# A change to a kernel

A Trainium2 kernel in Tile. Each change is traced through the code before it is run; then its result is given, and at the end why.

## The inputs

From the reference program:

~~~python
D_MODEL = 1024
BATCH = 1
SEQ = 1024
DEPTH = 2
DEC_BATCH = 8
DEC_SEQ = 1
PAST_LEN = 1024
PAGE_SIZE = 128
N_MIXERS = 2
N_A = (DEPTH + 1) // 2
N_B = DEPTH // 2
D_RNN = D_MODEL
LRU_BLOCKS = 4
LRU_BW = D_RNN // LRU_BLOCKS
LRU_C = 8.0
CONV_W = 4
N_HEADS = 16
N_KV = 4
GROUP = N_HEADS // N_KV
HEAD_DIM = 64
Q_DIM = N_HEADS * HEAD_DIM
KV_DIM = N_KV * HEAD_DIM
QKV_DIM = Q_DIM + 2 * KV_DIM
WINDOW = 128
BLOCK = WINDOW
D_FF = 4 * D_MODEL
RMS_EPS = 1e-6
NEG_INF = -1e30
kernel_name = "hybrid_rglru_swa_sink_decoder_step"
_drawn_inputs = setup_inputs
def setup_inputs(seed: int = 0) -> dict:
    key = jax.random.key(seed)
    ks = jax.random.split(key, 24)
    f32 = jnp.float32
    w_buf = min(WINDOW, PAST_LEN)
    def nrm(k, shape, scale):
        return jax.random.normal(k, shape, f32) * scale
    u = jax.random.uniform(ks[15], (N_A, D_RNN), f32, minval=0.9, maxval=0.999)
    a_base = u ** (1.0 / LRU_C)
    lam = jnp.log(a_base) - jnp.log1p(-a_base)
    return {
        "x_prompt": nrm(ks[0], (BATCH, SEQ, D_MODEL), 1.0),
        "x_sample": nrm(ks[1], (DEC_BATCH, DEC_SEQ, D_MODEL), 1.0),
        "state_rglru_h": nrm(ks[2], (N_A, DEC_BATCH, D_RNN), 0.5),
        "state_rglru_conv": nrm(ks[3], (N_A, DEC_BATCH, CONV_W - 1, D_RNN), 1.0),
        "cache_swa_k": nrm(ks[4], (N_B, DEC_BATCH, w_buf, N_KV, HEAD_DIM), 1.0),
        "cache_swa_v": nrm(ks[5], (N_B, DEC_BATCH, w_buf, N_KV, HEAD_DIM), 1.0),
        "norm_mix_g": 1.0 + nrm(ks[6], (DEPTH, D_MODEL), 0.02),
        "norm_mlp_g": 1.0 + nrm(ks[7], (DEPTH, D_MODEL), 0.02),
        "lru_w_in": nrm(ks[8], (N_A, D_MODEL, 2 * D_RNN), D_MODEL ** -0.5),
        "lru_conv_w": nrm(ks[9], (N_A, CONV_W, D_RNN), CONV_W ** -0.5),
        "lru_conv_b": nrm(ks[10], (N_A, D_RNN), 0.01),
        "lru_w_a": nrm(ks[11], (N_A, LRU_BLOCKS, LRU_BW, LRU_BW), LRU_BW ** -0.5),
        "lru_b_a": nrm(ks[12], (N_A, D_RNN), 0.01),
        "lru_w_x": nrm(ks[13], (N_A, LRU_BLOCKS, LRU_BW, LRU_BW), LRU_BW ** -0.5),
        "lru_b_x": nrm(ks[14], (N_A, D_RNN), 0.01),
        "lru_lambda": lam,
        "lru_w_out": nrm(ks[16], (N_A, D_RNN, D_MODEL), D_RNN ** -0.5),
        "attn_w_qkv": nrm(ks[17], (N_B, D_MODEL, QKV_DIM), D_MODEL ** -0.5),
        "attn_q_norm": 1.0 + nrm(ks[18], (N_B, HEAD_DIM), 0.02),
        "attn_k_norm": 1.0 + nrm(ks[19], (N_B, HEAD_DIM), 0.02),
        "attn_sinks": nrm(ks[20], (N_B, N_HEADS), 0.5),
        "attn_w_out": nrm(ks[21], (N_B, Q_DIM, D_MODEL), Q_DIM ** -0.5),
        "mlp_w_up": nrm(ks[22], (DEPTH, D_MODEL, D_FF), D_MODEL ** -0.5),
        "mlp_w_down": nrm(ks[23], (DEPTH, D_FF, D_MODEL), 0.7 * D_FF ** -0.5),
    }
def setup_inputs(seed=0):
    import zlib
    import numpy as np
    out = dict(_drawn_inputs(seed))
    spreads = {}
    factors = {'norm_mlp_g': 2.911,
     'lru_b_a': 25.613,
     'lru_b_x': 8.0,
     'attn_q_norm': 45.392,
     'attn_k_norm': 7.856,
     'attn_sinks': 200.0}
    for name, (base, spread) in spreads.items():
        noise = np.random.default_rng([zlib.crc32(name.encode()), seed]).standard_normal(out[name].shape)
        drawn = base * np.exp(spread * noise) if base else spread * noise
        out[name] = __import__('jax').numpy.asarray(drawn.astype(out[name].dtype))
    for name, factor in factors.items():
        out[name] = (out[name] * factor).astype(out[name].dtype)
    return out
~~~

## The kernel

This version passes the check below. Parts that the changes do not touch are left out, as marked.

~~~python
import math
from contextlib import ExitStack
import numpy as np
import concourse.bass as bass
import concourse.tile as tile
from concourse import mybir
from concourse._compat import with_exitstack
F32 = mybir.dt.float32
F32R = mybir.dt.float32r
AF = mybir.ActivationFunctionType
ALU = mybir.AluOpType
PSUM = bass.MemoryType.PSUM
P = 128
D = 1024
M8 = D // P
SEQ = 1024
NS = 8
T = SEQ + NS
CH = T // 3
NCH = 3
DFF = 4096
NB = SEQ // P
HALF = T // 2
# ... lines 24 to 28 left out
RQ = 2 * P * 3
QT = T // 4
KCOLS = [slice(c * CH, (c + 1) * CH) for c in range(NCH)]
QCOLS = [slice(0, 3 * P), slice(3 * P, 6 * P), slice(6 * P, T)]
# ... lines 33 to 37 left out
VEC = {}
# ... lines 39 to 48 left out
C_DIST, C_ID, C_BLK = 0, 256, 384
# ... lines 50 to 53 left out
def trunk(ctx: ExitStack, tc: tile.TileContext, I, O):
    nc = tc.nc
    pe, act, dve, pool, sp = nc.tensor, nc.scalar, nc.vector, nc.gpsimd, nc.sync
    cp = ctx.enter_context(tc.tile_pool(name="cp", bufs=1))
    ap = ctx.enter_context(tc.tile_pool(name="ap", bufs=33))
    wp = ctx.enter_context(tc.tile_pool(name="wp", bufs=12))
    rp = ctx.enter_context(tc.tile_pool(name="rp", bufs=2))
    small = {}
    open_small = ctx.enter_context(ExitStack())
    psum = {}
    open_banks = ctx.enter_context(ExitStack())
# ... lines 65 to 70 stand in the diff
        open_small.close()
        small["kind"] = name[0]
        small["width"] = width
        small["pool"] = open_small.enter_context(tc.tile_pool(name=name, bufs=bufs, reuse_waits="tile"))
    swap_small("s0", 9)
    cnt = [0]
    def nm(s):
        cnt[0] += 1
        return f"{s}{cnt[0]}"
    def A(s="a"):
        return ap.tile([P, T], F32, tag="A", name=nm(s))
    def W(s="w"):
        return wp.tile([P, T], F32, tag="W", name=nm(s))
    def S(s="s", n=CH):
        t = small["pool"].tile([P, small["width"]], F32, tag="S", name=nm(s))
        return t if n == small["width"] else t[:, :n]
    BANKS = {"N": 1, "P": 3, "S": 2, "T": 1, "O": 1}
    ring = ["P", "P", "P", "S", "S", "T", "O"]
    turn = [0]
    def B(tag=None):
# ... lines 91 to 96 stand in the diff
    def quarters(x):
        return x.rearrange("p (b c) -> p b c", b=2)
    def inner(d):
        return quarters(d)[:, :, 0:QT]
    def r_(x):
        return x.bitcast(F32R)
    def cs(c):
        return c if isinstance(c, slice) else slice(c * CH, (c + 1) * CH)
# ... lines 105 to 110 left out
    ident = con[:, C_ID:C_ID + P]
    blk = con[:, C_BLK:C_BLK + P]
    distM = con[:, C_DIST:C_DIST + 256]
    def V(n, m=0):
        o, _ = VEC[n]
# ... lines 116 to 121 left out
    def fetch(n):
        while len(raws) < min(n, len(units)):
            name, j, src, _ = units[len(raws)]
# ... lines 125 to 127 left out
            if not direct:
                raws.append(small["pool"].tile([P, RQ], F32, tag="Q", name=nm("raw")))
            elif name[:2] == "ds" and j >= 2:
                raws.append(A("raw"))
            else:
                raws.append(rp.tile([P, D], F32, tag="R", name=nm("raw")))
            with ExitStack() as s:
                if name[:2] == "ds":
                    s.enter_context(tc.issue_after(last[("ds" if j else "dn") + name[2:]]))
                if name in ("k", "q") and j == 0:
                    s.enter_context(tc.issue_after(last["ds0"]))
                ins = sp.dma_start(raws[-1][:, 0:src.shape[1]], src).ins
                if j == 34 or name[:2] == "ds":
                    last[name] = ins
    def split_unit(raw, alloc, eng, parts=1):
        hi, lo = alloc("wh"), alloc("wl")
        for q in range(parts):
            sl = slice(q * D // parts, (q + 1) * D // parts)
            act.copy(r_(hi[:, sl]), raw[:, sl])
            eng.tensor_tensor(r_(lo[:, sl]), raw[:, sl], hi[:, sl], ALU.subtract)
        return hi, lo
    units = []
    loaded = {}
    def add_units(name, src, n, alloc=lambda j: W):
        for j in range(n):
            units.append((name, j, src[j], alloc(j)))
    for o in [("x", m) for m in range(4)] + LRU:
        if o[0] == "g":
            units.append(("gate", o[1], I["w_gate"][o[1]], W))
        elif o[0] in "xo":
            m = o[1] + (8 if o[0] == "x" else 0)
            units.append(("in", m, I["w_in"][m], W))
    add_units("wo0", I["w_out0"], 8, lambda j: W if j < 6 else A)
    for layer in range(2):
        add_units(f"up{layer}", I["w_up"][layer], 2 * NPAIR, lambda j: None)
        for b in range(4 * NCK):
            for j in range(2):
                units.append((f"dn{layer}", 2 * b + j, I[f"w_dn{layer}"][2 * b + j][:, 0:2 * P * len(CHUNKS[layer][b // 4])], None))
        add_units(f"ds{layer}", I[f"w_dn{layer}"][8 * NCK:], 2 * (NPAIR - NSP[layer]), lambda j: W)
        if layer == 0:
            for n, t in (("k", 0), ("q", 0), ("v", 0), ("v", 1), ("q", 1), ("q", 2), ("q", 3), ("k", 1),
                         ("q", 4), ("q", 5), ("q", 6), ("q", 7)):
                units.append((n, t, I["w_qkv"][{"q": 0, "k": 8, "v": 10}[n] + t], W))
            add_units("wo1", I["w_out1"], 8, lambda j: A if j in (2, 3) else W)
    index = {(n, j): k for k, (n, j, _, _) in enumerate(units)}
    nloaded = [0]
    def ensure(k):
        while nloaded[0] <= min(k, len(units) - 1):
            n, j, _, alloc = units[nloaded[0]]
# ... lines 177 to 182 left out
    def unit(n, j, ahead=2):
        k = index[(n, j)]
        for _ in range(ahead):
            if k + 1 < len(units) and units[k + 1][3] is not None:
                k += 1
        ensure(k)
        return loaded.pop((n, j))
# ... lines 190 to 202 stand in the diff
            pass
    def mm_group(*args, **kw):
        run(mm_steps(*args, **kw))
    def banks3(tag=None):
        return [B(tag)[:, :CH] for _ in range(NCH)]
    def proj(w, xs, **kw):
        for c in range(NCH):
            o = B()[:, :CH]
            mm_group([o], w, xs, [c], **kw)
            yield c, o
    last = {}
    def proj_many(ws, xs, evac, cols):
        for c in range(NCH):
            for i, w in enumerate(ws):
                sl = cols[i][c]
                o = B()[:, :sl.stop - sl.start]
                mm_group([o], w, xs, [sl])
                evac(i, c, o)
    def split_act_dve(hi, lo, src, sl, eng=dve):
        act.copy(r_(hi[:, sl]), src)
        eng.tensor_tensor(r_(lo[:, sl]), src, hi[:, sl], ALU.subtract)
    def block_sums(ps, s, w):
        hi, lo = S("shi"), S("slo")
        act.copy(r_(hi), s)
        dve.tensor_tensor(r_(lo), s, hi, ALU.subtract)
        pe.matmul(ps, lhsT=r_(w), rhs=r_(hi), start=True, stop=False)
        pe.matmul(ps, lhsT=r_(w), rhs=r_(lo), start=False, stop=True)
    class SumSq:
        def __init__(self, eng=dve):
            self.eng = eng
            self.last = None
            self.parts = []
        def add(self, x, m):
            s = S("sq")
            sq = act.activation(s, x, AF.Square).ins
            if m in (0, M8 - 1) or (m == M8 // 2 and self.eng is not dve):
                self.parts.append(s)
            else:
                eng = self.eng if m < M8 // 2 else dve
                self.last = eng.tensor_tensor(self.parts[-1], self.parts[-1], s, ALU.add).ins
            return sq, self.last
        def total(self, ps):
            s = self.parts[0]
            for x in self.parts[1:]:
                dve.tensor_tensor(s, s, x, ALU.add)
            block_sums(ps, s, ones)
    def rstd_m2(ps, out=None):
        r0, q = S("r0"), S("q")
        act.activation(q, ps, AF.Ln, bias=eps)
        act.activation(r0, q, AF.Exp, scale=-0.5)
        last["rstd"] = act.activation(q, r0, AF.Square).ins
        dve.scalar_tensor_tensor(q, ps, eps, q, ALU.add, ALU.mult)
        out = r0 if out is None else out
        dve.scalar_tensor_tensor(out, q, -3.0, r0, ALU.add, ALU.mult)
        return out
    def token_factors(ssq, out=None):
        ps = B("N")[:, :CH]
        with tc.high_priority():
            ssq.total(ps)
            return rstd_m2(ps, out)
    def norm_chunk(ssq, xs, gname, hs, c, engs=(dve, dve)):
        r = token_factors(ssq)
        for m in range(M8):
            t = S("t")
            dve.scalar_tensor_tensor(t, xs[m][:, cs(c)], V(gname, m), r, ALU.mult, ALU.mult)
            split_act_dve(hs[m][0], hs[m][1], t, cs(c), engs[m % 2])
    def pin_tables():
        tc.keep_in_program_order(act.preload_act_table_set("natural_log_exp_and_others"))
    def down_steps(w, srcs, xs, gname, hs, before=None, after=None, col=lambda m, k: k * P, early=0):
        for c in range(NCH):
            ssq = SumSq() if gname else None
            held = []
            if c == 0 and early:
                held = banks3("P")
                for m in range(3):
                    before(m, -1)
                    yield from mm_steps([held[m]], w(m), srcs, [c], col=lambda k: col(m, k), ks=range(early))
            for m in range(M8):
                if before:
                    before(m, c)
                o, ks = (held[m], range(early, M8)) if m < len(held) else (B("P" if held and m == 3 else None)[:, :CH], None)
                yield from mm_steps([o], w(m), srcs, [c], col=lambda k: col(m, k), ks=ks)
                dve.tensor_tensor(xs[m][:, cs(c)], o, xs[m][:, cs(c)], ALU.add)
                if after:
                    after(m, c)
                if gname:
                    with tc.high_priority():
                        ssq.add(xs[m][:, cs(c)], m)
            if gname:
                norm_chunk(ssq, xs, gname, hs, c)
    def entry_steps(w, srcs, xs, gname, r, spill, before, after, early=0):
        stats = []
        for c in range(NCH):
            ssq = SumSq()
            held = []
            if c == 0 and early:
# ... lines 299 to 301 left out
                for k in range(early):
                    for m in range(3):
                        yield from mm_steps([held[m]], w(m), srcs, [c], ks=(k,))
            for m in range(M8):
                if m == 4 and stats:
                    factors(stats.pop(), B("N"))
                before(m, c)
                o, ks = (held[m], range(early, M8)) if m < len(held) else (B("P" if held and m == 3 else None)[:, :CH], None)
                yield from mm_steps([o], w(m), srcs, [c], ks=ks)
                x, y = xs[m][:, cs(c)], S("y")
                dve.tensor_tensor(y, o, x, ALU.add)
                act.dma_start(spill[m][:, cs(c)], y)
                ssq.add(y, m)
                act.activation(x, y, AF.Copy, scale=V(gname, m))
                if c == NCH - 1:
                    after(m)
            stats.append((ssq, r[:, cs(c)]))
        rs["late"] = stats.pop()
    def factors(stat, ps):
        ssq, out = stat
        ssq.total(ps[:, :CH])
        rstd_m2(ps[:, :CH], out)
    def out_proj(name, srcs, xsrc, gname, r, spill, **kw):
        xs, ws = [], []
        def need(n):
            while len(ws) < n:
                m = len(ws)
                ws.append(unit(name, m, 0))
                xs.append(A("x"))
                sp.dma_start(xs[m], xsrc[m])
        rs["tok"] = xs
        return xs, need, entry_steps(lambda m: ws[m], srcs, xs, gname, r, spill, **kw)
    H0, H1 = slice(0, HALF), slice(HALF, T)
    def op_of(src, alloc, n):
        t = alloc("op")
        act.copy(r_(t[:, 0:n]), src)
        dve.tensor_tensor(r_(t[:, n:2 * n]), src, t[:, 0:n], ALU.subtract)
        return t[:, 0:n], t[:, n:2 * n]
    def op_at(hi, lo):
        act.copy(r_(hi), lo)
        dve.tensor_tensor(r_(lo), lo, hi, ALU.subtract)
        return hi, lo
    class TokenOps:
        def __init__(self, xs):
            self.pairs = [(xs[2 * j], xs[2 * j + 1]) for j in range(4)]
            self.ops = {n: [] for n in ("B11", "B21", "T3", "T2", "T1", "T4", "B22")}
        def make(self, name, js=range(4)):
            for j in js:
                self.ops[name].append(getattr(self, name)(*self.pairs[j], j))
# ... lines 351 to 388 left out
    SUMS = {"S1": ("A21", "A22", ALU.add), "S2": ("S1", "A11", ALU.subtract),
            "S3": ("A11", "A21", ALU.subtract), "S4": ("A12", "S2", ALU.subtract)}
    class PairWeights:
        def __init__(self, layer):
            self.layer = layer
            self.builds = []
            for key in dict.fromkeys((kind, q) for kind, q, _ in PROG):
# ... lines 396 to 402 left out
        def source(self, key, name):
# ... lines 404 to 411 left out
            if name not in src:
# ... lines 413 to 415 left out
                if name in ("S1", "S3"):
                    src[name, 1] = W("ws")
# ... lines 418 to 420 left out
        def build(self, upto):
            while self.n < min(upto, len(self.builds)):
# ... lines 423 to 429 left out
        def take(self, n):
            kind, q, i = PROG[n]
            k = (kind, q), BY[i][0]
            self.build(self.builds.index(k) + 1)
            return self.ops.pop(k)
# ... lines 435 to 441 left out
    def product(d, first, w, xs):
        n = len(xs)
        for j, (xh, xl) in enumerate(xs):
            for a, (wt, xt) in enumerate(((w[0], xh), (w[0], xl), (w[1], xh))):
                for b in range(2):
                    ins = pe.matmul(d[:, 512 * b:512 * b + QT], lhsT=r_(wt[:, j * P:j * P + P]),
# ... lines 448 to 460 left out
    class Ahead:
# ... lines 462 to 468 left out
        def fetch(self, c, upto, step):
            done = self.count[c] - len(self.left[c])
# ... lines 471 to 473 left out
        def split(self, step):
            with tc.issue_after(last["copy"]):
                while self.raw and self.raw[0][0] <= step - 4:
                    _, c, name, t = self.raw.pop(0)
# ... lines 478 to 493 left out
    def sums_kept(e, o, ops):
        t = small["pool"].tile([P, T], F32, tag="U", name=nm("ts"))
        def put(name, src):
            ops[name].append(op_of(src, A, HALF))
        dve.tensor_tensor(t[:, H0], e[:, H1], e[:, H0], ALU.subtract)
        dve.tensor_tensor(t[:, H1], o[:, H1], t[:, H0], ALU.subtract)
        yield
        put("T2", t[:, H1])
        yield
# ... lines 503 to 505 left out
        yield
# ... lines 507 to 509 left out
        yield
# ... lines 511 to 513 left out
    def mlp_products(layer, tok, pw, r, spill, acc, gnext, after):
        ahead = Ahead(layer)
        nsp, rest = NSP[layer], 2 * (NPAIR - NSP[layer])
        hs, raw = [], []
        xs = xd
        xs[:] = [None] * M8
        st, stores = {}, []
        def last_tile(k):
            lo, hi = A("hdl"), A("hdh")
            pool.dma_start(lo, hid[layer][k])
            return hi, lo
        for n, (kind, q, i) in enumerate(PROG):
# ... lines 526 to 529 left out
            if n == 6:
                factors(rs.pop("late"), DB("Y"))
# ... lines 532 to 536 left out
            wt = pw.take(n)
            first = up and q < 2
            final = (kind, q) in LASTS
            if i == 1:
                st[q] = {2: DB("X" if first and q == 1 else "Y"), "g": DB("G"), "e": A("he"), "o": A("ho")}
            z = st[q]
# ... lines 543 to 546 left out
            with ExitStack() as s:
                if final and i != 1:
                    s.enter_context(tc.issue_after(last["product"]))
                last["product"] = product(d, alone, wt, (tok if up else ahead).ops[x] if up else ahead.ops[q // 4][x])
            e, o, g = z["e"], z["o"], inner(z["g"])
            e0, e1, o0, o1 = [quarters(t[:, h]) for t in (e, o) for h in (H0, H1)]
            if i in (1, 6, 5) or i == 3:
                t, f = {1: (e0, g), 6: (o0, g), 5: (o1, g), 3: (e1, inner(d))}[i]
                with tc.high_priority():
                    last["copy"] = act.copy(t, f).ins
            if i == 2:
                dve.tensor_tensor(e0, inner(d), e0, ALU.add)
            elif i == 5:
                dve.tensor_tensor(o1, inner(z[7]), o1, ALU.add)
            if i == (3 if final else 5) and 3 in z:
                dve.tensor_tensor(e1, g, e1, ALU.add)
            elif i == 4:
                dve.tensor_tensor(o0, inner(d), o0, ALU.add)
# ... lines 565 to 571 left out
            elif ready:
                m, t = 2 * (q % 4) + (ready == "o"), z[ready]
                if q < 4 * NCK - 4:
                    pool.dma_start(acc[m], t, accum_op=ALU.add)
                else:
                    pool.dma_start(t, acc[m], accum_op=ALU.add)
                    xs[m] = t
            if i == (4 if 3 in z else 3):
                if up and q == KEPT[layer]:
                    stores.append(sums_kept(e, o, ahead.ops[0]))
                elif up and q < nsp:
                    stores.append(sums_of(e, o, hsum[layer][q]))
                del st[q]
# ... lines 585 to 591 left out
            elif not up:
# ... lines 593 to 596 left out
                else:
                    if k < rest:
                        raw.append(last_tile(k))
                    if k in (11, 15, 19, 23) and raw:
                        with tc.issue_after(last["copy"]):
                            hs.append(op_at(*raw.pop(0)))
        swap_banks(f"pd{layer}")
        swap_small(f"s{layer + 1}", *((9,) if layer else (8, QCOLS[0].stop)))
        ws = [unit(f"ds{layer}", j, min(2, rest - 1 - j)) for j in range(rest)]
        hn = [(A("hh"), A("hl")) for _ in range(M8)] if gnext else None
# ... lines 607 to 612 stand in the diff
        nsink_row = cp.tile([P, 1], F32, name="nsink_row")
        dve.tensor_scalar(qg, V("qg"), 0.0625, None, ALU.mult)
        dve.tensor_scalar(kg, V("kg"), -0.5, None, ALU.mult)
        dve.tensor_scalar(nsink, VV("sinks"), -1.0, None, ALU.mult)
        dve.tensor_scalar(nsink_row, V("sink_row"), -1.0, None, ALU.mult)
        qrow = aux[:, 0:P]
        qblk = qrow.rearrange("p (n t u i) -> p n t u i", n=NS, t=2, u=2)
        pool.memset(qrow, 0.0)
        ks = aux[:, P:P + 2 * NS].rearrange("p (t n) -> p t n", t=2)
# ... lines 622 to 624 left out
        halves = blk[:, 0:P:P // 2]
        def take_out(o):
            s, x = S("sq"), S("x")
            act.activation(s, o, AF.Square)
            act.copy(x, o)
            return s, x
# ... lines 631 to 637 stand in the diff
        kst = {}
        qs = {}
        lower, upper = slice(0, P // 2), slice(P // 2, P)
        def factors_of(y, x, st, q):
            act.activation(q, st, AF.Ln, bias=eps)
            act.activation(y, q, AF.Exp, scale=-0.5)
            act.activation(q, y, AF.Square)
            dve.scalar_tensor_tensor(q, st, eps, q, ALU.add, ALU.mult)
            dve.scalar_tensor_tensor(y, q, -3.0, y, ALU.add, ALU.mult)
            dve.scalar_tensor_tensor(x, st, eps, y, ALU.add, ALU.mult)
        def q_take(t, c, ps):
            p, i = divmod(t, 4)
            sl = QCOLS[c]
            n = sl.stop - sl.start
            if c == 0:
                qs[t] = (A("qh"), A("ql"))
            s, (hi, lo) = S("sq", n), [x[:, sl] for x in qs[t]]
            act.activation(s, ps, AF.Square)
            act.activation(r_(hi), ps, AF.Identity, scale=qg[:, 0:1])
            dve.scalar_tensor_tensor(r_(lo), ps, qg[:, 0:1], hi, ALU.mult, ALU.subtract)
            if c == 2:
                for u in range(2):
                    h = slice(64 * u, 64 * u + 64)
                    dve.tensor_copy(qblk[h, :, p, u, i], ps[h, SEQ - sl.start:T - sl.start])
            return s
        stq = {}
        def q_stats(t, c, s, part=False):
            if c == 0 or part:
# ... lines 666 to 672 stand in the diff
                factors_of(y, x, stq.pop(t)[:, sl], tmp[:, sl])
        def q_evac(t, c, ps):
            q_stats(t, c, q_take(t, c, ps), True)
        def k_evac(p, c, sx):
            if c == 0:
                kst[p] = (A("kh"), A("kl"))
            k = qk_norm(sx, kg[:, 0:1])
            if c == 2:
                o = 2 * CH
                kout = S("kout")
                pool.tensor_copy(kout[:, :P], k[:, SEQ - P - o:SEQ - o])
                sp.dma_start(O["k"][p], kout[:, :P])
# ... lines 685 to 704 stand in the diff
            o = (b % 4) * 256 + p * P + u * 64
            return v_tiles[b // 4][:, o:o + 64]
        def v_proj():
            w = [unit("v", 0, 1), unit("v", 1, 1)]
            def mms(o, sl):
                n = 0
                for k in range(M8):
                    wh, wl = w[k // 4]
                    xh, xl = hs[k]
                    ws = slice((k % 4) * 256, (k % 4) * 256 + 256)
                    for xt, wt in ((xh, wh), (xh, wl), (xl, wh)):
                        pe.matmul(o, lhsT=r_(xt[:, sl]), rhs=r_(wt[:, ws]), start=(n == 0), stop=(n == 3 * M8 - 1))
                        n += 1
            for b2 in range(NB // 2):
                ps = B("S")
                for j in range(2):
                    b = 2 * b2 + j
                    mms(ps[:, j * 256:j * 256 + 256], slice(b * P, b * P + P))
                (dve.tensor_copy if b2 % 2 else act.copy)(v_tiles[b2 // 2][:, (b2 % 2) * 512:(b2 % 2) * 512 + 512], ps)
                if b2 == 3:
                    vo = S("vo")
                    act.copy(vo[:, :256], ps[:, 256:512])
                    sp.dma_start(O["v"], vo[:, :256])
            ps = B("T")
            mms(ps[:NS, :256], slice(SEQ, T))
            vo = S("vo")
            act.copy(vo[:NS, :256], ps[:NS, :256])
            sp.dma_start(vnew.rearrange("h (n j) -> (h n) j", n=4), vo[:NS, :256])
        bias2 = A("bias")
        ses = [W("se")[:, :4 * 257].rearrange("p (t u k) -> p t u k", t=2, u=2) for _ in range(3)]
        outs = {}
        ohl = {}
        STEPS = [(t, b) for t in range(0, 8, 2) for b in range(NB)]
        osm = aux[:, 2 * P:2 * P + 8 * NS].rearrange("p (t n) -> p t n", t=8)
        live = {}
# ... lines 740 to 742 left out
        def stage_a(j):
            t0, b = STEPS[j]
            p, i = divmod(t0, 4)
            se, dn, ss = ses[j % 3], den[j % 3], [B("S") for _ in range(2)]
            k0 = max(b - 1, 0) * P
            n = P if b == 0 else 2 * P
            def bias(t, u):
                o = ((t - t0) * 2 + u) * 256
                return bias2[:, o + 256 - n:o + 256]
            for t in (t0, t0 + 1):
                for u in range(2):
                    pool.tensor_scalar(bias(t, u), distM[:, 256 - n:256], fac[t % 4][:, 2 * NB + 2 * b + u:2 * NB + 2 * b + u + 1],
                                       0.25 * SLOPES[head(t, u)], ALU.mult, ALU.mult)
            pool.tensor_copy(se.rearrange("p t u k -> p u t k")[:, :, :, 256],
                             nsink.rearrange("p (g i) -> p g i", g=4)[:, 2 * p:2 * p + 2, i:i + 2])
# ... lines 758 to 764 stand in the diff
                for u in range(2):
                    e, o = se[:, d, u, :], 2 * d + u
                    dve.tensor_tensor_reduce(
                        e[:, 256 - n:256], ss[u][:, d * 256:d * 256 + n], bias(t, u), scale=fac[t % 4][:, 2 * b + u:2 * b + u + 1],
                        scalar=nsink[:, head(t, u):head(t, u) + 1], op0=ALU.add, op1=ALU.min, accum_out=dn[:, o:o + 1])
                    act.activation(e[:, 256 - n:257], e[:, 256 - n:257], AF.Exp, scale=-1.0, bias=dn[:, o:o + 1],
                                   accum_out=dn[:, 4 + o:5 + o])
                dve.reciprocal(dn[:, 4 + 2 * d:6 + 2 * d], dn[:, 4 + 2 * d:6 + 2 * d])
                for u in range(2):
                    e = se[:, d, u, 256 - n:256]
                    pool.tensor_scalar(e, e, dn[:, 4 + 2 * d + u:5 + 2 * d + u], 0.0, ALU.mult, ALU.add)
        def stage_b(j):
            t0, b = STEPS[j]
            se, first = ses[j % 3], 1 if b == 0 else 0
            pw = W("pt")[:, :8 * P].rearrange("p (h u t q) -> p h u t q", h=2, u=2, t=2)
            for t in range(2):
# ... lines 781 to 787 stand in the diff
            t0, b = STEPS[j]
            if b == 0 and t0 < 6:
                for t in (t0, t0 + 1):
                    outs[t] = A("o")
            if b % 2 == 0:
                live["o"] = B("O")
            op = live["o"]
            pw = live.pop(("pt", j))
# ... lines 796 to 802 stand in the diff
                for t in (t0, t0 + 1):
                    src = op.rearrange("p (b t q) -> p b t q", b=2, t=2)[:, :, t - t0, :]
                    if t < 6:
                        (dve.tensor_copy if t % 2 else act.copy)(outs[t][:, dst].rearrange("p (b q) -> p b q", b=2), src)
                    else:
                        hi, lo = [x[:, dst].rearrange("p (b q) -> p b q", b=2) for x in ohl[t]]
                        last["o"] = act.copy(r_(hi), src).ins
                        dve.tensor_tensor(r_(lo), src, hi, ALU.subtract)
        kc, vc, zs = [], [], []
        def load_cache():
            z = S("z")
            sp.dma_start(z[:, 129:257], I["dist_s"])
            zs.append(z)
            for p in range(2):
                kt = A("kc")
                kv = kt[:, :D].rearrange("p (n j) -> p n j", n=NS)
                sp.dma_start(kv[:, :, 0:127], I["k_cache"][p])
                dve.tensor_copy(kv[:, :, 127], ks[:, p, :])
                sp.dma_start(O["ks"][p], kt[:, :D])
                kc.append(kv)
            for h in range(2):
                vt = A("vc")
                vv = vt[:, :D].rearrange("p (n j) -> p n j", n=4)
                for part in (slice(0, 112), slice(112, 127)):
                    sp.dma_start(vv[part], I["v_cache"][part, 4 * h:4 * h + 4, :])
                sp.dma_start(vt[127:128, :D], vnew[h:h + 1, :])
                sp.dma_start(O["vs"][h], vt[:, :D])
                vc.append(vv)
        def samples():
# ... lines 832 to 836 left out
            st = B("N")
            for u in range(2):
                pe.matmul(st[:, P:P + 1], lhsT=sq[:, :P], rhs=halves[:, u:u + 1], start=u == 0, stop=u == 1)
            factors_of(dd[:, 2:3], dd[:, 3:4], st[:, P:P + 1], dd[:, 4:5])
            dve.tensor_scalar(dd[:, 3:4], dd[:, 3:4], -0.25, None, ALU.mult)
            for n in range(NS):
                for p in range(2):
                    o = n * 16 + p * 8
                    pe.matmul(st[:, o:o + 8], lhsT=kc[p][:, n, :], rhs=qblk[:, n, p, :, :].rearrange("p u i -> p (u i)"),
                              start=True, stop=True)
                    yield
            sb = S("ssb")
            dve.tensor_copy(sb[:, :P], st[:, :P])
            st2 = B("N")
            pe.transpose(st2[:, :P], sb[:, :P], ident)
# ... lines 852 to 854 left out
            dve.tensor_tensor_reduce(z[:, 0:P], st2[:, :P], z[:, 129:257], scale=dd[:, 2:3], scalar=nsink_row[:, 0:1],
                                     op0=ALU.add, op1=ALU.min, accum_out=dd[:, 0:1])
# ... lines 857 to 860 left out
            st3 = B("N")
            pe.transpose(st3[:, :P], e[:, :P], ident)
            dve.tensor_copy(sb[:, P:2 * P], st3[:, :P])
            yield from range(8)
            st4 = B("N")
            for n in range(NS):
                for p in range(2):
# ... lines 868 to 870 left out
                    yield
# ... lines 872 to 874 left out
                p, i = divmod(t, 4)
                for u in range(2):
                    h = slice(64 * u, 64 * u + 64)
                    dve.tensor_copy(osm[h, t, :], sv[h, :, p, u, i])
        with tc.issue_after(last["copy"]):
            wk, wq = unit("k", 0, 1), unit("q", 0, 1)
# ... lines 881 to 891 stand in the diff
            split_act_dve(ohl[t][0], ohl[t][1], outs[t][:, sl], sl)
        def between(m, c):
            if c < 0 or (m, c) == (3, 0):
                need(m + 1)
            if m >= 4 and c == 0:
                need(min(m + 2, M8))
            if (m, c) == (6, 0):
                load_cache()
            if (m, c) == (1, 1):
                side.append(samples())
            if (m, c) == (0, 2):
                for t in range(8):
                    split_act_dve(ohl[t][0], ohl[t][1], osm[:, t, :], slice(SEQ, T))
        side = []
        fill = filler()
        def take(n):
            for _ in range(n):
                next(fill, None)
        NJ = len(STEPS)
        AHEAD, T1, TF, J0, TA, TB, EK = 2, 6, 8.9, 22, 3, 5, 6
        def ready(j):
            t0 = STEPS[j][0]
            return all(("q", t) in done for t in (t0, t0 + 1)) and ("k", t0 // 4) in done
        def step_a(j):
# ... lines 916 to 921 stand in the diff
        took, srcs = 0, [None] * 8
        for j in range(NJ):
            if j + AHEAD < NJ:
                step_a(j + AHEAD)
            if j == J0:
                run(fill)
                r1 = A("rt")
                rs["r1"] = r1
                xs, need, fill = out_proj("wo1", srcs, spill, "g_mlp1", r1, spill1, before=between, after=ahead(1), early=EK)
            if j < J0:
                n = int((j + 1) * TF) - int(j * TF)
            else:
                for t in range(2 * (j - J0), min(2 * (j - J0) + 2, 6)):
                    split_o(t, cs(0))
                    srcs[t] = ohl[t]
                n = min(TA, 3 * EK - took) if j < NJ - 2 else TB
                took += n
            if j == J0 + 2:
                for t in (6, 7):
                    srcs[t] = ohl[t] = (A("oh"), A("ol"))
            if J0 - 1 <= j < J0 + 3:
                ensure(index["wo1", j - J0 + 1])
            take(n // 2)
            stage_b(j)
            take(n - n // 2)
# ... lines 947 to 952 stand in the diff
        for _ in fill:
            for s in side:
                next(s, None)
        return xs
    warm, wo = S("warm"), B("N")
    pool.memset(warm[:, :P], 1.0)
    for _ in range(9):
        pe.matmul(wo[:, :P], lhsT=warm[:, :P], rhs=warm[:, :P], start=True, stop=True)
    xs = [A("x") for _ in range(M8)]
    raws += [A("raw") for _ in range(2)]
    order = {}
    def queue(eng, op, *a, **kw):
        with ExitStack() as s:
            if eng in order:
                s.enter_context(tc.issue_after(order[eng]))
            order[eng] = op(*a, **kw).ins
    def put_x(eng, ms, c):
        for m in ms:
            queue(eng, eng.dma_start, xs[m][:, cs(c)], I["xT"][m][:, cs(c)])
    def put_w(q):
        queue(sp, sp.dma_start, raws[q // 2][:, 512 * (q % 2):512 * (q % 2) + 512], I["w_first"][q])
    put_x(act, (1, 2, 3), 0)
    put_x(sp, (0,), 0)
    put_w(0)
    put_w(1)
    put_x(sp, (4, 5), 0)
    put_w(2)
    put_x(sp, (6, 7), 0)
    put_w(3)
    with tc.issue_after(order[sp]):
        fetch(4)
    for c in (1, 2):
        put_x(sp, range(M8), c)
    order.pop(act)
    pin_tables()
    act.copy(r_(ones), ones)
    hs = [(A("hh"), A("hl")) for _ in range(M8)]
# ... lines 990 to 997 left out
    pool.tensor_scalar(with_z, with_e, 1.0, 2.0, ALU.mult, ALU.add)
# ... lines 999 to 1001 left out
    pool.tensor_scalar(sp8, with_e, 1.0 / 19.0, 1.0 / 17.0, ALU.mult, ALU.add)
    for k in range(7, -1, -1):
        pool.tensor_tensor(sp8, sp8, with_e, ALU.mult)
        pool.tensor_scalar(sp8, sp8, 1.0, 1.0 / (2 * k + 1), ALU.mult, ALU.add)
    pool.tensor_tensor(sp8, sp8, with_z, ALU.mult)
    pool.tensor_scalar(sp8, sp8, 16.0, 0.0, ALU.mult, ALU.add)
    pool.tensor_scalar(with_e, lam, -8.0, 0.0, ALU.mult, ALU.max)
    pool.tensor_tensor(sp8, sp8, with_e, ALU.add)
    pool.tensor_scalar(nsp8, sp8, -1.0, 0.0, ALU.mult, ALU.add)
    rx = A("rt")
    def tokens(c, ms):
        for m in ms:
            x, (hi, lo), g = xs[m][:, cs(c)], hs[m], V("g_mix0", m)
            queue(act, act.activation, r_(hi[:, cs(c)]), x, AF.Copy, scale=g)
            queue(dve, dve.scalar_tensor_tensor, r_(lo[:, cs(c)]), x, g, hi[:, cs(c)], ALU.mult, ALU.subtract)
    def squares(c):
        ssq = SumSq()
        with tc.issue_after(order[act]), tc.issue_after(order[dve]):
            for m in range(M8):
                sq, add = ssq.add(xs[m][:, cs(c)], m)
                order[act], order[dve] = sq, add or order[dve]
        return ssq
    def factor(ssq, c):
        with tc.issue_after(last["mm"]):
            token_factors(ssq, rx[:, cs(c)])
    queue(sp, sp.dma_start, con, I["con"])
# ... lines 1028 to 1030 left out
    queue(sp, sp.dma_start, cst, I["conv_state"])
    h0 = cp.tile([P, M8, NS], F32, name="h0")
    queue(sp, sp.dma_start, h0, I["h_state"])
    sp.dma_start(O["conv"][:, :, 3:19].rearrange("p m (k n) -> p m k n", k=2), cst[:, :, 1:3, :])
    for k in range(3):
        wk = VV(f"cw{k}").unsqueeze(2).broadcast_to([P, M8, NS])
        pool.tensor_tensor(tap if k else pre, cst[:, :, k, :], wk, ALU.mult)
        if k:
            pool.tensor_tensor(pre, pre, tap, ALU.add)
# ... lines 1040 to 1043 left out
    def conv_evac(m, c, o):
# ... lines 1045 to 1047 left out
        with tc.high_priority():
            last["xr", m] = dve.tensor_tensor(xr[:, cs(c)], o, rx[:, cs(c)], ALU.mult).ins
        act.activation(xc[:, cs(c)], xr[:, cs(c)], AF.Identity, scale=V("cw3", m), bias=V("cb", m))
    def conv(m):
        xr, xc = xrc.pop(m)
        with tc.issue_after(last["xr", m if m < 6 else 6]):
            for d, w in ((1, "cw2"), (2, "cw1"), (3, "cw0")):
                dve.scalar_tensor_tensor(xc[:, d:SEQ], xr[:, 0:SEQ - d], V(w, m), xc[:, d:SEQ], ALU.mult, ALU.add)
            dve.tensor_tensor(xc[:, SEQ:T], xc[:, SEQ:T], pre[:, m, :], ALU.add)
        pool.dma_start(O["conv"][:, m, 19:27], xr[:, SEQ:T])
        pool.dma_start(O["conv"][:, m, 0:3], xr[:, SEQ - 3:SEQ])
        hi, lo = A("xch"), A("xcl")
        split_act_dve(hi, lo, xc, slice(0, T))
        xcs[m] = (hi, lo)
# ... lines 1062 to 1065 left out
    def xr_first():
        wf = [tuple(W("w") for _ in range(2)) for _ in range(2)]
        first = [wf[k // 4] for k in range(M8)]
        at = [lambda k, u=u: k // 2 % 2 * 512 + u * 256 + k % 2 * P for u in range(2)]
        ws = [first, first]
        nloaded[0] = 2
        pair = [B()[:, :CH] for _ in range(2)]
        for q in range(4):
            tokens(0, (2 * q,))
            sl = slice(512 * (q % 2), 512 * (q % 2) + 512)
            hi, lo = wf[q // 2]
# ... lines 1077 to 1093 left out
            for k, _ in enumerate(mm_steps([o], ws[m], hs, [c], **({"col": at[m]} if m < 2 else {}))):
# ... lines 1095 to 1119 left out
        for mm in range(2):
# ... lines 1121 to 1153 left out
    def gate_out(m):
# ... lines 1155 to 1160 left out
        hi, lo = A("goh"), A("gol")
# ... lines 1162 to 1183 left out
    xs, need, steps = out_proj("wo0", gl, I["xT"], "g_mlp0", r0, spill0, before=lambda m, c: need(m + 1), after=ahead(0))
# ... lines 1185 to 1187 left out
    hs = mlp(0, r0, spill0, "g_mix1", keep)
# ... lines 1189 to 1223 left out
    for ks in chunks:
# ... lines 1225 to 1228 left out
def _layout(a):
# ... lines 1230 to 1249 left out
    cols = lambda v: v.reshape(M8, P).T
# ... lines 1251 to 1276 left out
def _build(arrays):
    import concourse.bacc as bacc
    nc = bacc.Bacc("TRN2", target_bir_lowering=False, num_devices=1)
    I = {n: nc.dram_tensor(n, a.shape, mybir.dt.from_np(a.dtype), kind="ExternalInput").ap() for n, a in arrays.items()}
    O = {n: nc.dram_tensor("o_" + n, s, F32, kind="ExternalOutput").ap() for n, s in _OUT_SHAPES.items()}
# ... lines 1282 to 1284 left out
def kernel(**inputs):
# ... lines 1286 to 1301 left out
    ks = o["ks"].reshape(2, P, NS, P).transpose(2, 3, 0, 1).reshape(1, NS, P, 4, 64)
    vs = o["vs"].reshape(2, P, 4, 256).transpose(0, 2, 1, 3).reshape(1, NS, P, 4, 64)
    return tuple(np.ascontiguousarray(v) for v in (yp, ys, hp, cvp, kp, vp, hsm, cvs, ks, vs))
~~~

## The check

Each version is built for the chip and then run in the instruction-level simulator with its race detector on. The run must end, and the outputs must be finite and agree with the reference within bounds. A version can fail by a data race, a semaphore race, a deadlock, NaN or inf, wrong values, a read of memory that it has not written, or a refusal by the build. The simulator fills memory that was never written with NaN and refuses most reads of bytes that still belong to an earlier tile. Tile gives a tile its slot at its first write; tiles of one tag take their slots in the order in which the code first writes them, while other ready work may be reordered; a deadlock over slots is found when the kernel is built. The race detector takes semaphore waits and drains, with what follows from them, as order. Queue order serves between TensorE's matmuls and transposes, except in the row-tile case below; on another engine it does not order a compute instruction's write after an earlier compute instruction's read, whatever the distance. It also counts as data races, when nothing orders them, two engines on one PSUM bank and 32-partition quadrant, reads included; two matmuls from different row tiles of one tiling mode into one bank and quadrant; and two Pool instructions in which different Q7 cores both read or both write the same 16 partitions, the cores being counted from each operand's start partition. A wait on an engine's compute instruction covers its earlier compute instructions. Most reads of SBUF or PSUM bytes last written under another tensor's name are refused, padding included.

## Change 1, to the kernel above

~~~diff
--- before.py
+++ after.py
@@ -65,6 +65,7 @@
     rs = {}
     def swap_banks(name):
         open_banks.close()
+        psum["pair"] = name == "pa"
         psum["pool"] = open_banks.enter_context(tc.tile_pool(name=name, bufs=8, space=PSUM, reuse_waits="tile"))
     swap_banks("p0")
     def swap_small(name, bufs, width=CH):
@@ -91,6 +92,8 @@
         if tag is None:
             tag = ring[turn[0] % len(ring)]
             turn[0] += 1
+        if psum["pair"] and tag in ("N", "T"):
+            return psum["pool"].tile([P, 512], F32, tag="T", bufs=2, name=nm("bT"))
         return psum["pool"].tile([P, 512], F32, tag=tag, bufs=BANKS[tag], name=nm("b" + tag))
     def DB(tag):
         return psum["pool"].tile([P, 1024], F32, tag="D" + tag, bufs=2 if tag == "G" else 1, name=nm("bD"))
@@ -190,13 +193,21 @@
     def passes(w, x):
         (wh, wl), (xh, xl) = w, x
         return ((wh, xh), (wh, xl), (wl, xh))
+    strict = [False]
+    def chain(op, *a, **kw):
+        with ExitStack() as s:
+            if strict[0]:
+                s.enter_context(tc.issue_after(last["pe"]))
+            r = op(*a, **kw)
+        last["pe"] = r.ins
+        return r
     def mm_steps(outs, w, xs, chunks, col=lambda k: k * P, ks=None):
         nk = len(xs)
         for k in ks or range(nk):
             for a, (wt, xt) in enumerate(passes(w if isinstance(w, tuple) else w[k], xs[k])):
                 for o, c in zip(outs, chunks):
-                    last["mm"] = pe.matmul(o, lhsT=r_(wt[:, col(k):col(k) + P]), rhs=r_(xt[:, cs(c)]),
-                                           start=(k == 0 and a == 0), stop=(k == nk - 1 and a == 2)).ins
+                    last["mm"] = chain(pe.matmul, o, lhsT=r_(wt[:, col(k):col(k) + P]), rhs=r_(xt[:, cs(c)]),
+                                       start=(k == 0 and a == 0), stop=(k == nk - 1 and a == 2)).ins
             yield
     def run(steps):
         for _ in steps:
@@ -607,6 +618,7 @@
         run(down_steps(lambda m: ws, hs, xs, gnext, hn, after=after, col=lambda m, k: m * P))
         return hn
     def attention(hs):
+        swap_banks("pa")
         qg = cp.tile([P, 1], F32, name="qg")
         kg = cp.tile([P, 1], F32, name="kg")
         nsink = cp.tile([P, 16], F32, name="nsink")
@@ -631,7 +643,7 @@
         def qk_norm(sx, gcol):
             s, x = sx
             st = B("N")[:, :CH]
-            pe.matmul(st, lhsT=blk, rhs=s, start=True, stop=True)
+            chain(pe.matmul, st, lhsT=blk, rhs=s, start=True, stop=True)
             r = rstd_m2(st)
             dve.scalar_tensor_tensor(x, x, gcol, r, ALU.mult, ALU.mult)
             return x
@@ -666,7 +678,7 @@
                 stq[t] = B("N")
             lo, hi = 3 * c, min(3 * c + 3, NB)
             for b in range(lo, hi):
-                pe.matmul(stq[t][:, 2 * b:2 * b + 2], lhsT=s[:, (b - lo) * P:(b - lo) * P + P], rhs=halves, start=True, stop=True)
+                chain(pe.matmul, stq[t][:, 2 * b:2 * b + 2], lhsT=s[:, (b - lo) * P:(b - lo) * P + P], rhs=halves, start=True, stop=True)
             if c == 2 or part:
                 sl = slice(2 * lo if part else 0, 2 * hi)
                 y, x = (fac[t % 4][:, 2 * NB * k:2 * NB * k + 2 * NB][:, sl] for k in range(2))
@@ -685,20 +697,29 @@
                 pool.tensor_copy(ks[:, p, :], k[:, SEQ - o:T - o])
             split_act_dve(*kst[p], k, cs(c))
         done = {("q", 0), ("k", 0)}
-        def proj_steps(tag, w, cols, take, evac):
+        def proj_steps(w, cols, take, sx):
             ps = [B("P")[:, :sl.stop - sl.start] for sl in cols]
-            for k in range(M8):
-                for a, (wt, xt) in enumerate(passes(w, hs[k])):
-                    for c, sl in enumerate(cols):
-                        pe.matmul(ps[c], lhsT=r_(wt[:, k * P:k * P + P]), rhs=r_(xt[:, sl]),
-                                  start=(k == 0 and a == 0), stop=(k == M8 - 1 and a == 2))
+            def mm(k, a, c):
+                wt, xt = passes(w, hs[k])[a]
+                chain(pe.matmul, ps[c], lhsT=r_(wt[:, k * P:k * P + P]), rhs=r_(xt[:, cols[c]]),
+                      start=(k == 0 and a == 0), stop=(k == M8 - 1 and a == 2))
+            def by_chunk(ks):
+                for c in range(NCH):
+                    for k in ks:
+                        for a in range(3):
+                            mm(k, a, c)
+                        yield c, k
+            for _ in by_chunk((0, 1)):
+                yield
+            for k in range(2, M8 - 2):
+                for a in range(3):
+                    for c in range(NCH):
+                        mm(k, a, c)
                     yield
-            sx = [take(c, o) for c, o in enumerate(ps)]
-            yield
-            for c in range(NCH):
-                evac(c, sx[c])
+            for c, k in by_chunk((M8 - 2, M8 - 1)):
+                if k == M8 - 1:
+                    sx.append(take(c, ps[c]))
                 yield
-            done.add(tag)
         v_tiles = [W("v") for _ in range(2)]
         vnew = tc.dram_tile([2, D], F32, name="vnew")
         def vblk(b, p, u):
@@ -758,7 +779,7 @@
             for t in (t0, t0 + 1):
                 for a, (x, y) in enumerate(passes(kst[p], qs[t])):
                     for u, h in enumerate((lower, upper)):
-                        pe.matmul(ss[u][:, (t - t0) * 256:(t - t0) * 256 + n], lhsT=r_(y[h, b * P:b * P + P]), rhs=r_(x[h, k0:k0 + n]),
+                        chain(pe.matmul, ss[u][:, (t - t0) * 256:(t - t0) * 256 + n], lhsT=r_(y[h, b * P:b * P + P]), rhs=r_(x[h, k0:k0 + n]),
                                   start=(a == 0), stop=(a == 2))
             for t in (t0, t0 + 1):
                 d = t - t0
@@ -781,7 +802,7 @@
                 pt = B("T").rearrange("p (h u q) -> p h u q", h=2, u=2)
                 for h in range(first, 2):
                     for u in range(2):
-                        pe.transpose(pt[:, h, u, :], se[:, t, u, h * P:h * P + P], ident)
+                        chain(pe.transpose, pt[:, h, u, :], se[:, t, u, h * P:h * P + P], ident)
                 (dve.tensor_copy if t and t0 == 6 else act.copy)(pw[:, first:, :, t, :], pt[:, first:])
             live["pt", j] = pw
         def stage_c(j):
@@ -796,7 +817,7 @@
             first = 1 if b == 0 else 0
             for h in range(first, 2):
                 for u, half in enumerate((lower, upper)):
-                    pe.matmul(op[half, (b % 2) * 256:(b % 2) * 256 + 256], lhsT=vblk(b - 1 + h, t0 // 4, u),
+                    chain(pe.matmul, op[half, (b % 2) * 256:(b % 2) * 256 + 256], lhsT=vblk(b - 1 + h, t0 // 4, u),
                               rhs=pw[:, h, u, :, :].rearrange("p t q -> p (t q)"), start=(h == first), stop=(h == 1))
             if b % 2 == 1:
                 dst = slice((b - 1) * P, (b + 1) * P)
@@ -881,11 +902,27 @@
         proj_many([wk, wq], hs, lambda i, c, o: q_evac(0, c, o) if i else k_evac(0, c, take_out(o)), (KCOLS, QCOLS))
         v_proj()
         def filler():
-            for t in range(1, 8):
-                if t == 4:
-                    yield from proj_steps(("k", 1), unit("k", 1, 1), KCOLS, lambda c, o: take_out(o), lambda *a: k_evac(1, *a))
-                yield from proj_steps(("q", t), unit("q", t, 1 if t < 7 else 0), QCOLS, lambda *a, t=t: q_take(t, *a),
-                                      lambda *a, t=t: q_stats(t, *a))
+            late = None
+            def finish():
+                tag, evac, sx = late
+                for c in range(NCH):
+                    evac(c, sx[c])
+                done.add(tag)
+            for tag in [("q", 1), ("q", 2), ("q", 3), ("k", 1)] + [("q", t) for t in range(4, 8)]:
+                n, t = tag
+                sx = []
+                if n == "k":
+                    cols, grab, evac = KCOLS, lambda c, o: take_out(o), lambda *a: k_evac(1, *a)
+                else:
+                    cols, grab, evac = QCOLS, lambda *a, t=t: q_take(t, *a), lambda *a, t=t: q_stats(t, *a)
+                for i, _ in enumerate(proj_steps(unit(n, t, 1 if tag != ("q", 7) else 0), cols, grab, sx)):
+                    yield
+                    if i == 8 and late:
+                        finish()
+                        yield
+                late = tag, evac, sx
+            yield
+            finish()
         def split_o(t, sl):
             if t not in ohl:
                 ohl[t] = (A("oh"), A("ol"))
@@ -916,6 +953,7 @@
             while not ready(j):
                 take(1)
             stage_a(j)
+        strict[0] = True
         for j in range(AHEAD):
             step_a(j)
             take(T1)
@@ -947,6 +985,7 @@
             if j > 0:
                 stage_c(j - 1)
         stage_c(NJ - 1)
+        strict[0] = False
         for t in range(6):
             with tc.issue_after(last["o"]):
                 split_o(t, slice(CH, SEQ))
~~~

### Trace

**Step 1. Hunks in order.**
- `swap_banks` sets `psum["pair"]`, true only for pool "pa".
- `B`: in "pa", tags N and T both become tag "T" with `bufs=2`.
- `strict`, `chain`: a PE instruction may be queued behind `last["pe"]`. `mm_steps` goes through it.
- `attention` opens pool "pa".
- `qk_norm`, `q_stats`, the scores, the transposes and the PV matmuls go through `chain`.
- `proj_steps`: new (k, a, c) order. `take` runs per chunk, and evacuation moves out.
- `filler`: evacuation of unit n happens inside unit n+1, after i == 8.
- `strict[0]` is True from before the first `step_a` until after `stage_c(NJ - 1)`.

**Step 2. Banks in "pa".** P 3 + S 2 + T 2 + O 1 = 8 tiles of 512 fp32, one 2 KiB bank each, which is the 8 banks per partition. Under the old tags N 1 + T 1 also took two. The ring contains only P, S, T and O, and `B` turns N into tag "T", so no N slot is created beside the pair. `DB` tiles come from `mlp_products`; the swap to its own pool is among left-out lines. The flag comes from the name, so any other pool restores the old tags.

**Step 3. Does an old PSUM tile outlive the swap?** `mlp` ends with `run(down_steps(...))`, and its `norm_chunk` calls finish in the code before `return hn`. `rs["late"]` was popped at n == 6. No pd0 tile is named in `attention`.

**Step 4. Coverage in `proj_steps`.** `by_chunk((0, 1))` gives c 0, 1, 2 with k 0, 1: 6 yields. The middle covers k 2 to 5 with three passes: 12 yields. The tail covers k 6, 7 per chunk: 6 yields. Each (k, a, c) occurs once, 72 matmuls. For each bank the first is k=0, a=0 with `start`, and the last is k=7, a=2 with `stop`. The three accumulations interleave, but each `ps[c]` is its own P bank. The Trainium skill's PSUM page limits a start's clearing to its own bank, so no sum is lost. `take(c, ps[c])` follows k=7 of that chunk. `sx` is filled in order 0, 1, 2.

**Step 5. Closures.** `finish` reads `late` when called. At i == 8 that is still the previous unit, since `late = tag, evac, sx` follows the loop. The q lambdas bind `t=t`; the k ones use constant 1. The first unit has `late` None. Argument lists match `q_take(t, c, ps)`, `q_stats(t, c, s)` and `k_evac(p, c, sx)`. Unit order q1, q2, q3, k1, q4..q7 equals the unit list.

**Step 6. Can `while not ready(j)` spin for ever?** q1 costs 24 takes, later units 25 each. q1 finishes on take 34, q2 on 59, q3 on 84, k1 on 109, q4 on 134, q5 on 159, q6 on 184. After 24 + 7·25 = 199 comes one bare yield at 200, and take 201 runs the last `finish()`, then StopIteration is absorbed by `next(fill, None)`. `("q", 7)` does enter `done`.

**Step 7. Is `fac[t % 4]` overwritten early?** The first `step_a` consumes 34 takes, two T1 bring 46, and after iteration j the count is 46 + int((j+1)·8.9).
- q4 writes `fac[0]` at 134, iteration 9. The last reader of t = 0 is `stage_a(7)`, iteration 5.
- q6 writes `fac[2]` at 184, iteration 15. `stage_a(15)` is in iteration 13.
- q5 (159, iteration 12) and q7 (201, iteration 17) are later than their readers too.

Values are right in code order, and Tile tracks the accesses.

**Step 8. Do delayed `sx` tiles overrun S (8 slots)?** A q unit holds 3 squares. k1 holds s and x for three chunks: 6. Its `finish` adds r0 and q, 8 in all. After chunk 0 its s, x, r0 and q are dead, leaving room for `kout`. q3's squares are finished at i == 8 of k1, before any k1 take; q4's takes come after k1's finish. The old code also held 6 and added 2. The peak is unchanged.

**Step 9. A slots (33), since the filler now runs faster.** Old units cost 28 takes and new ones 25, so q5's pair comes at take 145, iteration 11, before `stage_a(15)`. Live then: hs 16, two k pairs 4, q2 to q5 8, bias 1, outs 0 to 3 4. The sum is 33, exactly full. q6's pair is written on take 170, the last of iteration 13 (46 + 124), after `stage_a(15)` frees k0, q2 and q3: 27 + 2 = 29. q7 at take 195, in iteration 16, makes 31. Outs 4, 5 come at `stage_c(17)` after hs is dead. Were anything else resident in A, q5's evacuation would wait on a later score step and strict order would close a cycle.

Does a hidden tile sit there? After the loop the old code already holds ohl 16, xs 8, the wo1 A pairs 4, kc and vc 4, and with r1 1 = 33 if all are live at once, while `aux` is still needed, so `aux` is likely not in A. The allocations of `fac`, `tmp` and `den` are left out; small column slices are all that is seen of them.

**Step 10. W slots (12).** v 2, ses 3, current and next weights 4, two `pt` tiles 2 = 11, as before. The `ensure` for wo1 starts at j = 21, when the projections are finished.

**Step 11. Does strict order deadlock on banks?** Edges always point to an earlier instruction, so they form no cycle by themselves. In code order `stage_b` fills and copies each pt; `stq[t]` is allocated and consumed within one `finish`; the next unit's P banks need takes already issued; `stage_a`'s S pair is read before the next `stage_a`. `live["o"]` spans only b even to b odd, one O bank. From J0 the early `held` uses three P banks after `run(fill)`, and m = 3 takes P after m = 0 is evacuated. No slot waits for a later instruction.

**Step 12. Unchained PE work.** `v_proj` ends before strict. `samples` joins `side` at (1, 1); the loop takes 18 early steps plus 10, reaching only m = 3, c = 0, so it runs with strict off. Its `st` or `st4` may hold one T slot while ring tiles or `factors` use the other, each consumed in turn.

**Step 13. Row tiles and operands.** Scores with 64-row operands still write `ss[0]` and `ss[1]`, separate banks. Moving between N and T users of one slot goes through a full read of the old tile. `chain` needs `.ins` on the results of `pe.matmul` and `pe.transpose`; matmul is already used so, and transpose is presumably alike. `last["pe"]` is set by `mm_steps` long before strict.

**Step 14. Weighing.** Nothing found breaks order, values or coverage. The riskiest new access is q5's `qs[t] = (A("qh"), A("ql"))` at 33 of 33 slots, closed by `ap` having `bufs=33` and by `stage_a(15)` preceding q6's pair. The residual risk is a build-time slot deadlock from an allocation in a left-out line. The forecast is a pass.

Verdict before the run: it passes the check (chance of passing: 82 in 100).

### Result

The version deadlocked.

~~~text
DeadlockException: Deadlock detected!
Tile raw1697_14641 (needed by I-14642, InstDMACopy from kernel.py::142) is waiting for a slot of tag 'R' of pool 'rp' (bufs=2); all of that tag's slots are held by raw1642_14186, raw1693_14633.
Tile ol1639_14183 (needed by I-14334, InstTensorTensor from kernel.py::831) is waiting for a slot of tag 'A' of pool 'ap' (bufs=33); all of that tag's slots are held by bias1303_11368, kh1461_12797, kl1462_12798, o1405_12308, o1406_12309, o1499_13066, o1500_13067, o1572_13765, o1573_13766, oh1603_14016, oh1605_14020, oh1624_14106, oh1626_14110, oh1634_14174, oh1636_14178, oh1638_14182, ol1604_14017, ol1606_14021, ol1625_14107, ol1627_14111, ol1635_14175, ol1637_14179, qh1535_13414, qh1561_13670, ql1536_13415, ql1562_13671, wh1616_14039, wh1643_14188, wl1617_14040, wl1644_14189, x1613_14033, x1 [cut]
Tile bO1664_14392 (needed by I-14393, InstMatmult from kernel.py::201) is waiting for a slot of tag 'O' of pool 'pa' (bufs=1); all of that tag's slots are held by bO1653_14271.
If the tiles on a line above must be live at the same time, raise bufs= for their tag or give some of them another tag.
  line 1327, in kernel: nc = _build(arrays)
  line 1321, in _build: with tile.TileContext(nc) as tc:
~~~

## Trying a fix

`ol1639`, head 6's low half, is refused an A slot. Its write at line 831 reads `bO1653`, so `bO1664` gets no O bank. Recounted at `stage_c(25)`, iteration 26: bias 1, k1 2, q6 and q7 4, `outs` 6, `ohl` 16, wo1 pairs 4, x 3: 36 tiles for 33 slots. The holder list is cut after `x1613`. Later scores would free q, k and bias, but `chain` with `strict[0] = True` queues them behind the PV matmul lacking its bank; before the change they could pass it. The R line follows, likely. With 33 slots and the strict order kept, three tiles must die sooner or be written later. `outs` 0 to 3 are complete by `stage_c(15)`, yet kept for splits after the loop. Splitting them whole keeps the strict order; heads 4 and 5 end only in `stage_c(23)`, after their in-loop split.

~~~diff
--- before.py
+++ after.py
@@ -971,5 +971,5 @@
             else:
                 for t in range(2 * (j - J0), min(2 * (j - J0) + 2, 6)):
-                    split_o(t, cs(0))
+                    split_o(t, slice(0, SEQ) if t < 4 else cs(0))
                     srcs[t] = ohl[t]
                 n = min(TA, 3 * EK - took) if j < NJ - 2 else TB
@@ -987,5 +987,5 @@
         stage_c(NJ - 1)
         strict[0] = False
-        for t in range(6):
+        for t in (4, 5):
             with tc.issue_after(last["o"]):
                 split_o(t, slice(CH, SEQ))
~~~

The splits at j = 22 and 23 release four `outs` tiles, so `stage_c(25)` brings A to 32 of 33 in code order, and the q, k and bias tiles die in iteration 29 before the fourth x. Every column is still split once, from the same values. W reaches 11 of 12 in the loop. The new risk is small; the larger one is a slot cycle or race after the loop, where N and T share banks, hidden so far by this deadlock. Chance of passing: 77 in 100.

The patched version passed the check.

The run confirms that the deadlock is gone and that no second fault shows; the patched version was not run on a chip. It does not prove either hunk alone, the likely R line or the exact slot totals. That three x tiles are written so early rests on the `c < 0` call of `between`, which stands in the left-out lines 299 to 301, and the holder list is cut inside the x tiles. The patch cures the fault and keeps `chain` everywhere. It gives up the later split of heads 0 to 3, no longer held behind `last["o"]`. The three x tiles written before chunk 0's sums are another place to mend.

## Why change 1 failed

The deciding rule is that a slot is given at the first write, in code order within a tag, while an `issue_after` edge holds an instruction behind an earlier one. The first half comes from the check's description, the second from `chain` in the code. Together they close a cycle when the instructions that would free a slot are queued behind one that waits for the blocked write. Before the change no such edge stood between the scores and the PV matmuls, so later scores could go first and release A.

On a chip. The build stops while the instructions are being ordered, so no program exists and nothing reaches a chip.

The trace in hindsight. Step 9 asked the right question at the wrong place. It counted A at q5, q6 and q7, skipped the iterations from J0 on, then jumped to "After the loop the old code already holds" and its 33. That total says nothing of the mix of q, k, bias, outs, ohl, x and wo1 tiles in between. The printed `c < 0` branch of `between`, the `ensure` range and `srcs[t] = ohl[t] = (A("oh"), A("ol"))` give the larger one.

Step 11 is false where it says "No slot waits for a later instruction". Edges that point backward in code order still close a cycle with a slot wait. Its remark that `live["o"]` spans one bank did not follow what frees that bank. Step 14 then named q5's pair as the riskiest access, which the message does not involve.

To carry over. When a change forces program order on one engine, recount each tightly sized tag at every overlap of phases: where demand exceeds `bufs`, find the instruction that frees a slot and check that it is not queued behind one that waits for the blocked write.
